# A change to a kernel

A Trainium2 kernel in Tile. Each change is traced through the code before it is run; then its result is given, and at the end why.

## The inputs

From the reference program:

~~~python
D_MODEL = 1024
BATCH = 1
SEQ = 1024
DEPTH = 2
N_MIXERS = 2
HEAD_DIM_A = 64
DIL_GROUPS = ((128, 1), (512, 4), (2048, 16))
HEADS_PER_GROUP_A = 6
N_HEADS_A = HEADS_PER_GROUP_A * len(DIL_GROUPS)
WIDTH_A = N_HEADS_A * HEAD_DIM_A
N_BUCKETS = 32
T5_MAX_DISTANCE = 1024
N_HEADS_B = 16
QK_NOPE_DIM = 64
QK_ROPE_DIM = 32
V_HEAD_DIM = 64
Q_LORA_RANK = 256
KV_LORA_RANK = 128
WIDTH_B = N_HEADS_B * V_HEAD_DIM
IN_B = Q_LORA_RANK + KV_LORA_RANK + QK_ROPE_DIM + WIDTH_B
ROPE_THETA = 10000.0
Q_BLOCK = 128
DEPTH_A = (DEPTH + N_MIXERS - 1) // N_MIXERS
DEPTH_B = DEPTH // N_MIXERS
DEEPNORM_ALPHA = (2.0 * DEPTH) ** 0.25
DEEPNORM_BETA = (8.0 * DEPTH) ** -0.25
LN_EPS = 1e-5
RMS_EPS = 1e-6
NEG_INF = -1e30
DA_HEADS = 4
DA_QK_DIM = 64
DA_V_DIM = 2 * DA_QK_DIM
DA_ROT_DIM = DA_QK_DIM // 4
ROPE_THETA_2 = 500000.0
RET_HEADS = 4
RET_QK_DIM = 32
RET_V_DIM = 2 * RET_QK_DIM
RET_THETA = 10000.0
RET_CHUNK = 128
POOL_GROUPS = 4
POOL_DIM = 64
IN_WIDTH = 2560
D_FF = 2816
def setup_inputs(seed=0):
    out = dict(first_inputs(seed))
    for name, value in second_inputs(seed + 1).items():
        if name != "x":
            out[name + "_2"] = value
    return out
def setup_inputs(seed=0):
    import zlib
    import numpy as np
    out = dict(_drawn_inputs(seed))
    spreads = {}
    factors = {'rel_bias': 8.0, 'ada_b': 8.0, 'b_q_norm': 8.0, 'b_w_uq': 7.866, 'b_kv_norm': 8.0}
    for name, (base, spread) in spreads.items():
        noise = np.random.default_rng([zlib.crc32(name.encode()), seed]).standard_normal(out[name].shape)
        drawn = base * np.exp(spread * noise) if base else spread * noise
        out[name] = __import__('jax').numpy.asarray(drawn.astype(out[name].dtype))
    for name, factor in factors.items():
        out[name] = (out[name] * factor).astype(out[name].dtype)
    return out
~~~

## The kernel

This version passes the check below. Parts that the changes do not touch are left out, as marked.

~~~python
# ... lines 1 to 3 stand in the diff
import concourse.bass as bass
import concourse.bacc as bacc
import concourse.tile as tile
from concourse import bass_utils, mybir
from concourse.masks import make_identity
F32 = mybir.dt.float32
F32R = mybir.dt.float32r
I32 = mybir.dt.int32
AF = mybir.ActivationFunctionType
OP = mybir.AluOpType
AX = mybir.AxisListType
PSUM = bass.MemoryType.PSUM
DRAM = bass.MemoryType.DRAM
P = 128
S = 1024
D = 1024
NT = 8
KT = 8
NEG = -1e30
WA = 1152
DILS = (1, 4, 16)
ALPHA = 4.0 ** 0.25
HB = 16
IN_B = 1440
DFF = 2816
NCT = DFF // P
def host_constants():
# ... lines 31 to 33 left out
    for g, dil in enumerate(DILS):
        for i in range(512):
            off = i - 255
            if abs(off) > 64:
                oh[32, g, i] = 1.0
                continue
            rel = off * dil
# ... lines 41 to 76 left out
    cm = np.where(idx[None, :] <= idx[:, None], 0.0, NEG).astype(f)
# ... lines 78 to 85 left out
class UT:
    def __init__(self, k, name):
        self.hi = [k.ut.tile([P, 4, KT, P], F32R, tag=f"uh{h}", name=f"uh{h}_{name}") for h in range(2)]
        self.lo = [k.ut.tile([P, 4, KT, P], F32R, tag=f"ul{h}", name=f"ul{h}_{name}") for h in range(2)]
    def rhs(self, part, half, kt):
        return (self.hi if part == 0 else self.lo)[half][:, :, kt, :]
    def lhs(self, part, t, kt):
        return (self.hi if part == 0 else self.lo)[t // 4][:, t % 4, kt, :]
class Pools:
    def __init__(self, rest, tags):
        self.rest, self.tags = rest, tags
    def tile(self, shape, dtype, **kw):
        return self.tags.get(kw.get("tag"), self.rest).tile(shape, dtype, **kw)
class TagPool:
    def __init__(self, k, ctx, name, bufs, side):
        self.k, self.ctx, self.name, self.bufs, self.side, self.pools = k, ctx, name, bufs, side, {}
    def reserve(self, *tags):
        for t in tags:
            self.pools[t] = self.k.pool(self.ctx, f"{self.name}_{t}", bufs=self.bufs, side=self.side)
    def tile(self, shape, dtype, **kw):
        t = kw.get("tag") or kw["name"]
        if t.startswith("dconst"):
            return self.pools["dconst"].tile(shape, dtype, **kw)
        if t not in self.pools:
            self.reserve(t)
        return self.pools[t].tile(shape, dtype, **kw)
PASSES = ((1, 0), (0, 0), (0, 1))
class Kern:
    def __init__(self, nc, tc, ins, out):
        self.nc, self.tc, self.i, self.out = nc, tc, ins, out
        self.n = 0
        self.ready = {}
        self.pin = False
        self.ps = Pools(None, {})
    def mm(self, *args, **kw):
        ins = self.nc.tensor.matmul(*args, **kw)
        if self.pin:
            self.tc.keep_in_program_order(ins)
    def tr(self, *args):
        ins = self.nc.tensor.transpose(*args)
        if self.pin:
            self.tc.keep_in_program_order(ins)
    def nm(self, s):
        self.n += 1
        return f"{s}_{self.n}"
    def pool(self, ctx, name, bufs=1, space=None, side="left"):
        kw = {} if space is None else {"space": space}
        if space != DRAM:
            kw["side"] = side
        return ctx.enter_context(self.tc.tile_pool(name=self.nm(name), bufs=bufs, **kw))
    def tags(self, ctx, name, bufs=1, side="left"):
# ... lines 137 to 141 left out
    def pp(self, tag, bufs, shape=None):
        return self.ps.tile(shape or [P, 512], F32, tag=tag, bufs=bufs, name=self.nm(tag))
    def raw(self, shape=None):
        return self.wr.tile(shape or [P, 1024], F32, tag="wr", bufs=5, name=self.nm("wr"))
    def split(self, hi, lo, src, scale=None):
        nc = self.nc
        if scale is None:
            nc.scalar.copy(hi, src)
            nc.vector.tensor_tensor(lo, src, hi.bitcast(F32), OP.subtract)
        else:
            nc.scalar.mul(hi, src, scale)
            nc.vector.scalar_tensor_tensor(lo, src, scale, hi.bitcast(F32), OP.mult, OP.subtract)
    def wsplit(self, hi, lo, raw, eng=None, cut=1):
        self.nc.vector.tensor_copy(hi, raw)
        n = hi.shape[-1] // cut
        for c in range(cut):
            cs = slice(c * n, (c + 1) * n)
            (eng or self.nc.gpsimd).tensor_tensor(lo[..., cs], raw[..., cs], hi[..., cs].bitcast(F32), OP.subtract)
    def bcast_load(self, dst, row):
        self.nc.sync.dma_start(dst, row.partition_broadcast(P))
    def load_w(self, pool, w, c0, n, kts=KT, tag="w", bufs=None, dve=0, cut=1):
        nc = self.nc
        step = min(kts, max(1, 1024 // n))
        res = []
        kw = {} if bufs is None else {"bufs": bufs}
        for k0 in range(0, kts, step):
            m = min(step, kts - k0)
            r = self.raw([P, step, n])
            nc.sync.dma_start(r[:, :m], w[k0 * P:(k0 + m) * P, c0:c0 + n].rearrange("(k p) n -> p k n", p=P))
            hi = pool.tile([P, step, n], F32R, tag=tag + "h", name=self.nm(tag + "h"), **kw)
            lo = pool.tile([P, step, n], F32R, tag=tag + "l", name=self.nm(tag + "l"), **kw)
            eng = nc.vector if dve and (k0 // step) % dve == 0 else nc.gpsimd
            self.wsplit(hi[:, :m], lo[:, :m], r[:, :m], eng, cut)
            res += [(hi[:, j], lo[:, j]) for j in range(m)]
        return res
# ... lines 177 to 188 stand in the diff
        for kt in range(kts):
            for a, b in PASSES:
                self.mm(ps, lhs(b, kt), w[kt][a][:, cols], start=(m == 0), stop=(m == 3 * kts - 1))
                m += 1
    def transposes(self, dst, src, n):
        for k in range(n):
            self.tr(dst[:, k], src[:, k * P:(k + 1) * P], self.ident)
    def to_T(self, src, ut, t):
        for h in range(2):
            ps = self.pp("t", 2, [P, 4, P])
            self.transposes(ps, src[:, h * 512:(h + 1) * 512], 4)
            ks = slice(h * 4, h * 4 + 4)
            self.split(ut.hi[t // 4][:, t % 4, ks], ut.lo[t // 4][:, t % 4, ks], ps)
    def rsqrt(self, y, v, pool, src=None, mul=1.0, eps=0.0):
        nc = self.nc
        t = pool.tile(list(v.shape), F32, tag="rs", bufs=4, name=self.nm("rs"))
        yi = y.bitcast(I32)
        if src is not None:
            nc.vector.tensor_scalar(v, src, mul, eps, OP.mult, OP.add)
        nc.vector.tensor_scalar(yi, v.bitcast(I32), 1, None, OP.arith_shift_right)
        if v.shape[-1] == 1 and len(v.shape) == 2:
            m = pool.tile(list(v.shape), F32, tag="rs2", bufs=4, name=self.nm("rs"))
            nc.vector.tensor_scalar(m, v, -0.5, None, OP.mult)
            nc.vector.tensor_scalar(yi, yi, -1, 0x5F3759DF, OP.mult, OP.add)
            for _ in range(3):
# ... lines 214 to 217 left out
        for _ in range(3):
# ... lines 219 to 221 left out
    def silu2(self, out, src, tmp):
        self.nc.scalar.activation(tmp, src, AF.Tanh, scale=0.5)
        self.nc.vector.scalar_tensor_tensor(out, tmp, 1.0, src, OP.add, OP.mult)
    def rms_rstd(self, src, n, eps, junk, pool):
        nc = self.nc
        ss = pool.tile([P, 1], F32, tag="ss", bufs=4, name=self.nm("ss"))
        nc.scalar.activation(junk, src, AF.Square, accum_out=ss)
# ... lines 229 to 232 left out
    def setup(self, ctx):
        nc = self.nc
        self.cp = self.pool(ctx, "const")
        self.wr = self.pool(ctx, "wraw")
        self.ut = self.pool(ctx, "ut")
        self.dr = self.pool(ctx, "dram", space=DRAM)
        self.ident = self.cp.tile([P, P], F32, name="ident")
        make_identity(nc, self.ident)
        self.xs = [self.dr.tile([S, D], F32, name=f"xs{j}") for j in range(2)]
        self.modd = self.dr.tile([4, 1024], F32, name="modd")
    def transposed_columns(self, dst, rows_ap, nrow, pool):
        nc = self.nc
        t = pool.tile([nrow, P], F32, tag="tc", bufs=2, name=self.nm("tc"))
        nc.sync.dma_start(t, rows_ap)
        ps = self.pp("t", 2)
        self.tr(ps[:, :nrow], t, self.ident[:nrow, :nrow])
        nc.vector.tensor_copy(dst, ps[:, :nrow])
    def phase_A(self, x_in):
        nc, i = self.nc, self.i
        with ExitStack() as ctx:
            self.wp = self.tags(ctx, "wp", bufs=3)
            ut = UT(self, "a")
            cs = self.cp.tile([P, KT], F32, name="cs")
            tvd = self.dr.tile([18, 512], F32, name="tvd")
            tbd = self.dr.tile([18, P, 512], F32, name="tbd")
            with ExitStack() as c0:
                tp = self.tags(c0, "a0", side="right")
                self.psum(c0, "txm")
                c8 = tp.tile([P, KT], F32, name="c8")
# ... lines 262 to 265 left out
                for t in range(NT):
                    xt = tp.tile([P, D], F32, tag="xt", bufs=4, name=self.nm("xt"))
                    nc.scalar.dma_start(xt, x_in[t * P:(t + 1) * P, :])
                    for h in range(2):
                        ps = self.pp("x", 4, [P, 4, P])
                        self.transposes(ps, xt[:, h * 512:(h + 1) * 512], 4)
                        dst = xT[:, h * 4:h * 4 + 4, t * P:(t + 1) * P]
                        if h:
                            nc.scalar.copy(dst, ps)
                        else:
                            nc.vector.tensor_copy(dst, ps)
# ... lines 277 to 281 left out
                cz = tp.tile([P, KT + 1, 256], F32, name="cz")
                nc.gpsimd.memset(cz, 0.0)
                for kt in range(KT + 1):
                    nc.gpsimd.tensor_copy(cz[:, kt, ::17], (cs[:, kt:kt + 1] if kt < KT else self.ones).to_broadcast([P, 16]))
                acc = tp.tile([P, 2, 1024], F32, name="acc")
                mp = self.pp("m", 1, [16, P])
                self.ready[0] = self.load_w(self.wp, i["a_w_in"][0], 0, P)
                def add_rows(j, kt, src, start=False, stop=False):
                    for q in range(8):
                        c = j * 8 + q
                        self.mm(mp, cz[:, kt, c * 16:c * 16 + 16], src[:, q * P:(q + 1) * P],
                                         start=start and c == 0, stop=stop and c == 15)
                KD = 6
                for kt in range(KT):
                    for j in range(2):
# ... lines 297 to 300 left out
                        elif kt == 0:
                            nc.vector.tensor_scalar(acc[:, j], r, cs[:, 0:1], None, OP.mult)
                        else:
                            nc.vector.scalar_tensor_tensor(acc[:, j], r, cs[:, kt:kt + 1], acc[:, j], OP.mult, OP.add)
                for j in range(2):
                    add_rows(j, KT, acc[:, j], stop=True)
                row = tp.tile([16, P], F32, name="row")
                nc.vector.tensor_copy(row, mp)
                mt = self.pp("t", 2)
                self.tr(mt[:, :16], row, self.ident[:16, :16])
                nc.vector.tensor_tensor(mc, mc, mt[:, :16], OP.add)
                for kt in range(KT):
                    xm = tp.tile([P, S], F32, tag="xt", bufs=4, name=self.nm("xm"))
                    nc.vector.tensor_scalar(xm, xT[:, kt], mc[:, 8 + kt:9 + kt], mc[:, kt:kt + 1], OP.mult, OP.add)
                    for h in range(2):
                        hs = slice(h * 512, (h + 1) * 512)
                        nc.scalar.activation(ut.hi[h][:, :, kt], xT[:, kt, hs], AF.Identity,
                                             bias=mc[:, kt:kt + 1], scale=mc[:, 8 + kt:9 + kt])
                        eng = nc.gpsimd if h and kt % 2 else nc.vector
                        eng.tensor_tensor(ut.lo[h][:, :, kt], xm[:, hs].rearrange("p (t n) -> p t n", n=P),
                                          ut.hi[h][:, :, kt].bitcast(F32), OP.subtract)
# ... lines 322 to 324 left out
                nc.vector.memset(rb[32:33, :], NEG)
                nc.scalar.dma_start(rb[:32, :], i["rel_bias"])
                tvs = []
                for g in range(3):
                    ps = self.pp("x", 4)
                    self.mm(ps[:6, :], rb[:, g * 6:(g + 1) * 6], oh[:, g, :], start=True, stop=True)
                    tvs.append(tp.tile([6, 512], F32, tag="tv", bufs=3, name=self.nm("tv")))
                    nc.vector.tensor_copy(tvs[g], ps[:6, :])
                for g in range(3):
                    nc.sync.dma_start(tvd[g * 6:(g + 1) * 6, :], tvs[g])
                    nc.sync.dma_start(tbd[g * 6:(g + 1) * 6],
                                      tvd[g * 6:(g + 1) * 6, None, :].to_broadcast([6, P, 512]))
            self.psum(ctx, "tg")
            c1 = ExitStack()
            self.psum(c1, "", "so")
            ag = self.tags(ctx, "ag")
            lp = Pools(self.tags(c1, "al", side="right"), {t: ag for t in ("sg", "wb", "xs", "o")})
            yT = self.dr.tile([WA, S], F32, name="yTa")
            std = self.dr.tile([3, S, 12], F32, name="std")
            wtd = self.dr.tile([3, 3, 2, S], F32, name="wtd")
# ... lines 345 to 391 stand in the diff
            r = self.raw()
            nc.sync.dma_start(r, i["ada_w"][layer, kt * P:(kt + 1) * P, part * 1024:(part + 1) * 1024])
            if kt == 0:
# ... lines 395 to 400 stand in the diff
            qs = slice(q * 512, (q + 1) * 512)
            ps = self.pp("t", 2)
            self.mm(ps[:1], self.ones, acc[:, qs], start=True, stop=True)
            if part == 1:
                nc.vector.scalar_tensor_tensor(ab[:, qs], ps[:1], 1.0, ab[:, qs], OP.add, OP.add)
            else:
# ... lines 407 to 413 stand in the diff
        def perm(ap):
            return ap.rearrange("p (i d) -> p d i", d=dil)
        def flat(ap):
# ... lines 417 to 496 stand in the diff
                                                   OP.mult, OP.add)
                else:
# ... lines 499 to 550 stand in the diff
        nc.sync.dma_start(st, std[hp].rearrange("(t p) (a g s) -> p t a g s", p=P, a=2, g=3))
        mn = lp.tile([P, NT, 2], F32, tag="st1", bufs=1, name=self.nm("st1"))
        e = lp.tile([P, NT, 2, 3], F32, tag="st2", bufs=1, name=self.nm("st2"))
        z = lp.tile([P, NT, 2, 3], F32, tag="st3", bufs=1, name=self.nm("st3"))
        zz = lp.tile([P, NT, 2], F32, tag="st4", bufs=1, name=self.nm("st4"))
        nc.vector.tensor_reduce(mn, st[:, :, :, :, 0], AX.X, OP.min)
        for g in range(3):
            nc.vector.tensor_tensor(e[:, :, :, g], mn, st[:, :, :, g, 0], OP.subtract)
        nc.scalar.activation(e, e, AF.Exp)
        for g in range(3):
            nc.vector.tensor_tensor(z[:, :, :, g], e[:, :, :, g], st[:, :, :, g, 1], OP.mult)
        nc.vector.tensor_reduce(zz, z, AX.X, OP.add)
        nc.vector.reciprocal(zz, zz)
        for g in range(3):
            nc.vector.tensor_tensor(z[:, :, :, g], e[:, :, :, g], zz, OP.mult)
        for g in range(3):
            for a in range(2):
                nc.sync.dma_start(wtd[hp, g, a, :].rearrange("(t p) -> p t", p=P), z[:, :, a, g])
    def rope_pairs(self, eng, a, b, cos, sin, pool, shp):
# ... lines 570 to 576 left out
    def phase_B(self, ut):
        nc, i = self.nc, self.i
        w_in = i["b_w_in"][0]
        sgd = self.dr.tile([1024, S], F32, name="sgd")
        yT = self.dr.tile([1024, S], F32, name="yTb")
        rd = self.dr.tile([HB, S], F32, name="rdb")
        with ExitStack() as ctx:
            kp = self.tags(ctx, "bk")
            cr = ExitStack()
            rp = self.tags(cr, "bl", side="right")
            lat = [rp.tile([P, 3, S], F32R, name=self.nm("lat")) for _ in range(2)]
            kbuf = [[kp.tile([96, S], F32R, name=self.nm("kb")) for _ in range(2)] for _ in range(4)]
            rope = kp.tile([P, NT, 2, 16], F32, name="rope32")
            nc.sync.dma_start(rope, i["k_rope32"])
            with ExitStack() as c1:
                gp = self.tags(c1, "b1g", bufs=2)
                c0 = ExitStack()
                lp = self.tags(c0, "b1", side="right")
                self.psum(c1, "tn", "g")
# ... lines 596 to 598 left out
                w = self.load_w(lp, w_in, 0, 416, tag="wb", bufs=4)
                for t in range(NT):
                    ps = self.pp("n", 2)
                    self.gemm_N(ps[:, :416], w, slice(0, 416), lambda b, kt: ut.lhs(b, t, kt))
# ... lines 603 to 606 left out
                    for j, (a, n) in enumerate(((0, 256), (256, 128))):
                        nc.scalar.activation(junk[:, :n], ps[:, a:a + n], AF.Square, accum_out=ss[:, j:j + 1])
                        nc.vector.tensor_scalar(ss[:, j:j + 1], ss[:, j:j + 1], 1.0 / n, 1e-6, OP.mult, OP.add)
                    self.rsqrt(rr, ss, lp)
                    for j, (a, n) in enumerate(((0, 256), (256, 128))):
                        nc.vector.scalar_tensor_tensor(c[:, a:a + n], ps[:, a:a + n], rr[:, j:j + 1], gq[:, a:a + n],
                                                       OP.mult, OP.mult)
                    nc.scalar.copy(c[:, 384:416], ps[:, 384:416])
# ... lines 615 to 618 left out
                    self.tr(tp[:32, 3, :], c[:, 384:416], self.ident)
                    ts = slice(t * P, (t + 1) * P)
                    self.split(lat[0][:, :, ts], lat[1][:, :, ts], tp[:, :3])
                    self.split(kbuf[0][0][64:96, ts], kbuf[0][1][64:96, ts], tp[:32, 3])
                c0.close()
                for j in range(8):
                    ps = [self.pp("g", 4) for _ in range(2)]
                    self.gemm_T(self.load_w(gp, w_in, 416 + j * P, P), ut, ps)
                    sg = gp.tile([P, S], F32, tag="sg", bufs=1, name=self.nm("sg"))
                    for h in range(2):
                        th = gp.tile([P, 512], F32, tag="th", bufs=2, name=self.nm("th"))
# ... lines 630 to 635 left out
            parts = [(list(range(a, b)), yb[a:b]) for a, b in ((0, 4), (4, 6), (6, 7), (7, 8))]
            ct = ExitStack()
# ... lines 638 to 640 left out
            with ExitStack() as c2:
                tail = self.mla_heads(c2, cr, lat, kbuf, rope, sgd, yT, rd, begin_tail)
        return self.tail_finish(ct, tail, parts[1:], i["b_w_out"][0], self.xs[0], 1)
    def mla_heads(self, ctx, cr, lat, kbuf, rope, sgd, yT, rd, begin_tail):
        nc, i = self.nc, self.i
        lp = self.tags(ctx, "b2")
# ... lines 647 to 651 left out
        def quad_w(qd):
# ... lines 653 to 659 left out
            vt = self.ut.tile([P, NT, 4, P], F32R, tag=("uh1", "ul1")[qd % 2], name=self.nm("v"))
            quad[qd] = (qr, wv, vt, wq)
        def quad_q(qd, t, ps):
            qr, _, _, wq = quad[qd]
# ... lines 664 to 668 left out
        def quad_v(qd, t, ps):
            _, wv, vt, _ = quad[qd]
# ... lines 671 to 674 left out
        def pair_k(qd, pr, half):
            wv = quad[qd][1]
            hs = slice(half * 512, (half + 1) * 512)
# ... lines 678 to 680 left out
            for a in range(2):
                kb = kbuf[pr * 2 + a]
                self.split(kb[0][0:64, hs], kb[1][0:64, hs], ps[a * 64:(a + 1) * 64])
        def pair_o(j):
            sg = lp.tile([P, S], F32, tag="sgb", bufs=1, name=self.nm("sg"))
            nc.sync.dma_start(sg, sgd[j * P:(j + 1) * P, :])
            pair[j] = (sg, lp.tile([P, S], F32, tag="ob", bufs=2, name=self.nm("o")))
        def head_qT(head, h):
            if h == 0:
                head_q[head] = [lp.tile([96, NT, P], F32R, tag=n, bufs=2, name=self.nm(n)) for n in ("qh", "ql")]
            qh, ql = head_q[head]
# ... lines 692 to 696 left out
        def scores(n):
            head, t = divmod(n, NT)
            if t == 0:
                stats[head] = lp.tile([P, NT], F32, tag="smb", bufs=2, name=self.nm("sm"))
            qh, ql = head_q[head]
            kh, kl = kbuf[head % 4]
            sp = self.pp("s", 2, [P, 1024])
            for half in range(2):
                hs = slice(half * 512, (half + 1) * 512)
                for m, (x, y) in enumerate(((ql, kh), (qh, kh), (qh, kl))):
                    self.mm(sp[:, hs], x[:, t, :], y[:, hs], start=(m == 0), stop=(m == 2))
            nm = lp.tile([P, 1], F32, tag="nmb", bufs=4, name=self.nm("nm"))
            nc.vector.tensor_reduce(nm, sp, AX.X, OP.max, negate=True)
            pe = lp.tile([P, S], F32, tag="pe", bufs=2, name=self.nm("pe"))
            nc.scalar.activation(pe, sp, AF.Exp, bias=nm, accum_out=stats[head][:, t:t + 1])
            probs[n] = pe
        def transpose(n):
            qp = n // 2
            if n % 2 == 0:
                outs[qp] = self.ut.tile([P, 2, KT, 256], F32R, tag=("uh0", "ul0")[qp % 2], name=self.nm("pt"))
            pt, pe = outs[qp], probs.pop(n)
            qs = slice(n % 2 * P, (n % 2 + 1) * P)
            for h in range(2):
                tp = self.pp("t", 2, [P, 4, P])
                self.transposes(tp, pe[:, h * 512:(h + 1) * 512], 4)
                ks = slice(h * 4, h * 4 + 4)
                self.split(pt[:, 0, ks, qs], pt[:, 1, ks, qs], tp)
        def values(qp, part):
            head = qp // 4
            hq, a = head % 4, head % 2
            pt, vt, o = outs[qp], quad[head // 4][2], pair[head // 2][1]
# ... lines 728 to 742 left out
        def finish(head):
            sm = stats.pop(head)
            nc.vector.tensor_scalar(sm, sm, 2.0, None, OP.mult)
            nc.vector.reciprocal(sm, sm)
            nc.sync.dma_start(rd[head].rearrange("(t p) -> p t", p=P), sm)
            if head % 2:
                j = head // 2
                sg, o = pair.pop(j)
                rb = self.raw()
                for b in range(2):
                    nc.sync.dma_start(rb[b * 64:(b + 1) * 64, :], rd[j * 2 + b].partition_broadcast(64))
                nc.gpsimd.tensor_tensor(sg, sg, rb, OP.mult)
                nc.gpsimd.tensor_tensor(o, o, sg, OP.mult)
                nc.sync.dma_start(yT[j * P:(j + 1) * P, :], o)
# ... lines 757 to 764 left out
        self.pin = True
        for n in range(NQ + 4):
            head, t = divmod(n, NT)
# ... lines 768 to 773 left out
            more = head + 2 < HB and qd * 4 + 4 < HB
# ... lines 775 to 794 left out
            if n == NQ - NT - 1:
                tail = begin_tail()
        self.pin = False
# ... lines 798 to 801 left out
        for n, kt in enumerate(kts):
# ... lines 803 to 808 left out
    def tail_begin(self, ctx, parts, w_out, layer, eng):
        pool = self.tags(ctx, "fe", side="right")
        if layer == 0:
            self.psum(ctx, "", "y")
        gate = self.raw()
        self.bcast_load(gate, self.modd[0] if layer == 0 else self.modd[3])
        w = self.tail_weights(pool, w_out, [k for ks, _ in parts for k in ks], gate, eng)
        return pool, gate, w, parts
    def tail_finish(self, ctx, early, late, w_out, x_res, layer):
        nc, i = self.nc, self.i
        ut = UT(self, f"n{layer}")
# ... lines 820 to 895 left out
        w_in = i["w_in_2"][l]
# ... lines 897 to 921 left out
                yy = self.wr.tile([P, 2, 4, P], F32R, tag="wr", bufs=5, name=self.nm("wr"))
# ... lines 923 to 971 left out
        qk = lp.tile([P, NT, 256], F32, name="rqk")
        sg = lp.tile([P, NT, 256], F32, name="rsg")
# ... lines 974 to 1001 left out
        for half in range(2):
# ... lines 1003 to 1067 left out
        rs = lp.tile([P, NT, 4], F32, name=self.nm("rrs"))
# ... lines 1069 to 1077 left out
    def diff_attention(self, dp, wn, l, ut, w_in, mixd, late_pool, begin_tail, more_tail):
# ... lines 1079 to 1099 left out
        vs = []
# ... lines 1101 to 1108 left out
        lp = late_pool()
# ... lines 1110 to 1121 left out
        def project(n):
            h, t = divmod(n, NT)
            ps = self.pp("g", 2)[:, :256]
            self.gemm_N(ps, wq[h], slice(0, 256), lambda b, kt: ut.lhs(b, t, kt))
            c = dp.tile([P, 6, 64], F32, tag="dc", bufs=3, name=self.nm("dc"))
            nc.scalar.mul(c[:, 0:2].rearrange("p a b -> p (a b)"), ps[:, :P], 0.125)
            nc.scalar.copy(c[:, 2:].rearrange("p (a e) b -> p a e b", a=2),
                           ps[:, P:].rearrange("p (a b) -> p a b", a=2)[:, :, None, :].to_broadcast([P, 2, 2, 64]))
            self.rope_pairs(nc.gpsimd, c[:, :, 0:8], c[:, :, 8:16],
                            rope[:, t, 0, None, :].to_broadcast([P, 6, 8]),
                            rope[:, t, 1, None, :].to_broadcast([P, 6, 8]), dp, [P, 6, 8])
            raw_qk[n] = c
# ... lines 1134 to 1152 left out
        def scores(n, m):
            h, t = divmod(n, NT)
            W = (t + 1) * P
# ... lines 1156 to 1179 left out
        def transpose(n, half):
            t = n % NT
            if half * 4 > t:
                return
            m = min(4, t + 1 - half * 4)
            hi, lo = (lp.tile([P, 4, P], F32R, tag=f"dp{x}{half}", bufs=1, name=self.nm("dp")) for x in "hl")
            tp = self.pp("t", 2, [P, 4, P])
            self.transposes(tp, ex[n][0][0][:, half * 512:], m)
            self.split(hi[:, :m], lo[:, :m], tp[:, :m])
            pt.setdefault(n, []).extend((hi[:, j], lo[:, j]) for j in range(m))
# ... lines 1190 to 1208 left out
        def finish(n):
            h, t = divmod(n, NT)
            if n >= 0 and t % 4 == 3:
                oa, ss = oas.pop(n // 4)
                rr = lp.tile([P, 4], F32, tag="drr", bufs=2, name=self.nm("drr"))
                nc.vector.tensor_scalar(ss, ss, 1.0 / P, 1e-6, OP.mult, OP.add)
                self.rsqrt(rr, ss, lp)
                for j in range(4):
                    nc.vector.scalar_tensor_tensor(oa[:, j], oa[:, j], rr[:, j:j + 1], gs, OP.mult, OP.mult)
                nc.sync.dma_start(mixd[(t - 3) * P:(t + 1) * P, h * P:(h + 1) * P].rearrange("(t p) n -> p t n", p=P), oa)
        NQ = 4 * NT
        load_qk(0)
        self.pin = True
# ... lines 1222 to 1244 left out
        self.pin = False
# ... lines 1246 to 1260 left out
        ut = UT(self, f"m{l}")
        w_early, _, raws, ys = early
# ... lines 1263 to 1325 left out
    def phase_mlp(self, l, ut, x_res, last):
        nc, i = self.nc, self.i
        G = 2
# ... lines 1329 to 1421 left out
        ut, xd = k.phase_A(ins["x"][0])
# ... lines 1423 to 1425 left out
        ut, xd = k.phase_B(ut)
# ... lines 1427 to 1445 left out
    res = bass_utils.run_bass_kernel_spmd(nc, [arrays], core_ids=[0])
    return np.asarray(res.results[0]["out"]).reshape(1, S, D)
~~~

## The check

Each version is built for the chip and then run in the instruction-level simulator with its race detector on. The run must end, and the outputs must be finite and agree with the reference within bounds. A version can fail by a data race, a semaphore race, a deadlock, NaN or inf, wrong values, a read of memory that it has not written, or a refusal by the build. The simulator fills memory that was never written with NaN and refuses most reads of bytes that still belong to an earlier tile. Tile gives a tile its slot at its first write; tiles of one tag take their slots in the order in which the code first writes them, while other ready work may be reordered; a deadlock over slots is found when the kernel is built.

## Change 1, to the kernel above

~~~diff
--- before.py
+++ after.py
@@ -1,3 +1,4 @@
+import itertools
 import math
 from contextlib import ExitStack, contextmanager
 import numpy as np
@@ -177,12 +178,13 @@
     def gemm_T(self, w, ut, out, cols=slice(0, P)):
         nc = self.nc
         for half in range(2):
-            n = 0
-            for kt in range(KT):
-                for a, b in PASSES:
-                    self.mm(out[half], w[kt][a][:, cols], ut.rhs(b, half, kt),
-                                     start=(n == 0), stop=(n == 3 * KT - 1))
-                    n += 1
+            self.gemm_T_half(w, ut, half, out[half], cols)
+    def gemm_T_half(self, w, ut, half, ps, cols=slice(0, P)):
+        n = 0
+        for kt in range(KT):
+            for a, b in PASSES:
+                self.mm(ps, w[kt][a][:, cols], ut.rhs(b, half, kt), start=(n == 0), stop=(n == 3 * KT - 1))
+                n += 1
     def gemm_N(self, ps, w, cols, lhs, kts=KT):
         nc = self.nc
         m = 0
@@ -345,47 +347,86 @@
             parts = [([3 * g + hp for g in range(3)], yT.rearrange("(g h p) n -> h g p n", g=3, p=P)[hp])
                      for hp in range(3)]
             w_in = i["a_w_in"][0]
-            mod_jobs = [(0, 2), (1, 0), (1, 1), (1, 2)]
-            for hp in range(3):
-                os = []
-                for g in range(3):
-                    os.append(self.dil_group(lp, ut, w_in, hp, g, tbd, std))
-                    if mod_jobs:
-                        self.mod_job(lp, cs, *mod_jobs.pop(0))
-                self.dil_weights(lp, hp, std, wtd)
-                if hp == 1:
-                    self.load_conv(lp)
-                gws = [self.load_w(self.wp, w_in, 3 * WA + g * 384 + hp * P, P) for g in range(3)]
-                if hp == 2:
-                    c1.close()
-                    ct = ExitStack()
-                    tail = self.tail_begin(ct, parts[:2], i["a_w_out"][0], 0, nc.vector)
-                for g in range(3):
-                    c0 = g * 384 + hp * P
-                    ps = [self.pp("g", 2) for _ in range(2)]
-                    self.gemm_T(gws[g], ut, ps)
-                    sg = lp.tile([P, S], F32, tag="sg", bufs=2, name=self.nm("sg"))
-                    for h in range(2):
-                        hs = slice(h * 512, (h + 1) * 512)
-                        th = lp.tile([P, 512], F32, tag="xs", bufs=3, name=self.nm("th"))
-                        self.silu2(sg[:, hs], ps[h], th)
-                    wb = lp.tile([P, S], F32, tag="wb", bufs=1, name=self.nm("wb"))
-                    for a in range(2):
-                        nc.sync.dma_start(wb[a * 64:(a + 1) * 64, :], wtd[hp, g, a, :].partition_broadcast(64))
-                    nc.vector.tensor_tensor(sg, sg, wb, OP.mult)
-                    nc.gpsimd.tensor_tensor(sg, sg, os[g], OP.mult)
-                    nc.sync.dma_start(yT[c0:c0 + P, :], sg)
+            groups = [(hp, g) for hp in range(3) for g in range(3)]
+            qkv = {}
+            fills = {j: self.dil_project(lp, ut, w_in, *groups[j], qkv) for j in range(9)}
+            for _ in fills[0]:
+                pass
+            mods = [(0, 2), (1, 0), (1, 1), (1, 2)]
+            conv = self.load_conv(lp)
+            self.pin = True
+            os, pend = {}, []
+            def step(job):
+                if job:
+                    job.scores()
+                if pend:
+                    pend[0].transpose()
+                yield
+                if pend:
+                    pend.pop().values()
+                if job:
+                    pend.append(job)
+            for j, (hp, g) in enumerate(groups):
+                jobs = self.dil_batches(lp, hp, g, tbd, std, qkv[j], os)
+                more = [fills[j + 1]] if j < 8 else []
+                if hp and g == 0:
+                    more = [self.dil_gate(lp, ut, w_in, hp - 1, gg, os, wtd, yT) for gg in range(3)] + more
+                if j == 3:
+                    more.append(conv)
+                steps = {0: 7, 1: 7, 2: 7, 3: 21, 6: 13}.get(j, 7 if j < 8 else 0)
+                more = itertools.chain(*more)
+                done = 0
+                acc = self.mod_sum(lp, cs, *mods[j]) if j < len(mods) else None
+                for m, job in enumerate(jobs):
+                    for _ in step(job):
+                        while done * len(jobs) < steps * (m + 1):
+                            next(more, None)
+                            done += 1
+                    if m == 0 and hp and g == 0:
+                        self.dil_weights(lp, hp - 1, std, wtd)
+                for _ in more:
+                    pass
+                if acc is not None:
+                    self.mod_row(lp, acc, *mods[j])
+            for _ in step(None):
+                pass
+            self.dil_weights(lp, 2, std, wtd)
+            self.pin = False
+            c1.close()
+            ct = ExitStack()
+            tail = self.tail_begin(ct, parts[:2], i["a_w_out"][0], 0, nc.vector)
+            for g in range(3):
+                for _ in self.dil_gate(lp, ut, w_in, 2, g, os, wtd, yT):
+                    pass
         return self.tail_finish(ct, tail, parts[2:], i["a_w_out"][0], x_in, 0)
+    def dil_gate(self, lp, ut, w_in, hp, g, os, wtd, yT):
+        nc = self.nc
+        c0 = g * 384 + hp * P
+        w = self.load_w(self.wp, w_in, 3 * WA + c0, P)
+        ps = [self.pp("g", 2) for _ in range(2)]
+        sg = lp.tile([P, S], F32, tag="sg", bufs=2, name=self.nm("sg"))
+        for h in range(2):
+            self.gemm_T_half(w, ut, h, ps[h])
+            th = lp.tile([P, 512], F32, tag="xs", bufs=3, name=self.nm("th"))
+            self.silu2(sg[:, h * 512:(h + 1) * 512], ps[h], th)
+            yield
+        wb = lp.tile([P, S], F32, tag="wb", bufs=1, name=self.nm("wb"))
+        for a in range(2):
+            nc.sync.dma_start(wb[a * 64:(a + 1) * 64, :], wtd[hp, g, a, :].partition_broadcast(64))
+        nc.vector.tensor_tensor(sg, sg, wb, OP.mult)
+        nc.gpsimd.tensor_tensor(sg, sg, os[hp, g], OP.mult)
+        nc.sync.dma_start(yT[c0:c0 + P, :], sg)
     def load_conv(self, lp):
         i = self.i
         self.cw = []
         for l in range(2):
             cw = self.cp.tile([P, 4, 2 * NCT], F32, name=f"cw{l}")
-            for j in range(3):
-                self.transposed_columns(cw[:, j], i["conv_w_2"][l, j].rearrange("(c p) -> c p", p=P), 2 * NCT, lp)
-            self.transposed_columns(cw[:, 3], i["conv_b_2"][l].rearrange("(c p) -> c p", p=P), 2 * NCT, lp)
             self.cw.append(cw)
-    def mod_job(self, lp, cs, layer, part):
+            for j in range(4):
+                row = i["conv_w_2"][l, j] if j < 3 else i["conv_b_2"][l]
+                self.transposed_columns(cw[:, j], row.rearrange("(c p) -> c p", p=P), 2 * NCT, lp)
+                yield
+    def mod_sum(self, lp, cs, layer, part):
         nc, i = self.nc, self.i
         acc = lp.tile([P, 1024], F32, tag="wb", bufs=1, name=self.nm("macc"))
         for kt in range(KT):
@@ -395,6 +436,9 @@
                 nc.vector.tensor_scalar(acc, r, cs[:, 0:1], None, OP.mult)
             else:
                 nc.vector.scalar_tensor_tensor(acc, r, cs[:, kt:kt + 1], acc, OP.mult, OP.add)
+        return acc
+    def mod_row(self, lp, acc, layer, part):
+        nc, i = self.nc, self.i
         ab = lp.tile([1, 1024], F32, tag="sg", bufs=2, name=self.nm("mab"))
         nc.sync.dma_start(ab, i["ada_b"][layer, None, part * 1024:(part + 1) * 1024])
         for q in range(2):
@@ -407,7 +451,7 @@
                 nc.vector.tensor_tensor(ab[:, qs], ps[:1], ab[:, qs], OP.add)
         slot = {(0, 2): 0, (1, 0): 1, (1, 1): 2, (1, 2): 3}[(layer, part)]
         nc.sync.dma_start(self.modd[slot, None, :], ab)
-    def dil_group(self, lp, ut, w_in, hp, g, tbd, std):
+    def dil_project(self, lp, ut, w_in, hp, g, res):
         nc = self.nc
         dil = DILS[g]
         c0 = g * 384 + hp * P
@@ -417,80 +461,117 @@
             return ap.rearrange("p (d i) -> p d i", d=dil)
         hl = S // dil // 2
         halves = [slice(0, hl), slice(hl, 2 * hl)]
-        def project(wc):
+        out = res[hp * 3 + g] = []
+        def project(wc, evac):
             w = self.ready.pop(wc + c0, None) or self.load_w(self.wp, w_in, wc + c0, P)
-            ps = [self.pp("g", 2) for _ in range(2)]
-            self.gemm_T(w, ut, ps)
-            return ps
-        qk = []
+            for h in range(2):
+                ps = self.pp("g", 2)
+                self.gemm_T_half(w, ut, h, ps)
+                evac(h, perm(ps))
+                yield
         for nme, wc in (("q", 0), ("k", WA)):
-            ps = project(wc)
             if g == 2:
                 t = lp.tile([P, S], F32, tag=nme + "h", bufs=2, name=self.nm(nme + "f"))
-                for h in range(2):
-                    if nme == "q":
-                        nc.scalar.copy(flat(t)[:, :, halves[h]], perm(ps[h]))
-                    else:
-                        nc.vector.tensor_copy(flat(t)[:, :, halves[h]], perm(ps[h]))
-                qk.append((t, None))
+                out.append((t, None))
+                copy = nc.scalar.copy if nme == "q" else nc.vector.tensor_copy
+                yield from project(wc, lambda h, ps: copy(flat(t)[:, :, halves[h]], ps))
             else:
                 hi = lp.tile([P, S], F32R, tag=nme + "h", bufs=2, name=self.nm(nme + "h"))
                 lo = lp.tile([P, S], F32R, tag=nme + "l", bufs=2, name=self.nm(nme + "l"))
-                for h in range(2):
-                    self.split(flat(hi)[:, :, halves[h]], flat(lo)[:, :, halves[h]], perm(ps[h]))
-                qk.append((hi, lo))
-        ps = project(2 * WA)
+                out.append((hi, lo))
+                yield from project(wc, lambda h, ps: self.split(flat(hi)[:, :, halves[h]], flat(lo)[:, :, halves[h]], ps))
         vt = lp.tile([P, S], F32, tag="vt", bufs=1, name=self.nm("vt"))
-        for h in range(2):
-            nc.scalar.copy(flat(vt)[:, :, halves[h]], perm(ps[h]))
+        yield from project(2 * WA, lambda h, ps: nc.scalar.copy(flat(vt)[:, :, halves[h]], ps))
         vh = lp.tile([P, NT, P], F32R, tag="vh", bufs=2, name=self.nm("vh"))
         vl = lp.tile([P, NT, P], F32R, tag="vl", bufs=2, name=self.nm("vl"))
+        out.append((vh, vl))
         for h in range(2):
             tp = self.pp("t", 2, [P, 4, P])
             self.transposes(tp, vt[:, h * 512:(h + 1) * 512], 4)
             self.split(vh[:, h * 4:h * 4 + 4], vl[:, h * 4:h * 4 + 4], tp)
-        (qh, ql), (kh, kl) = qk
-        o = lp.tile([P, S], F32, tag="o", bufs=3, name=self.nm("o"))
-        for a in range(2):
-            head = g * 6 + hp * 2 + a
-            r0 = a * 64
-            T = lp.tile([P, 384], F32, tag="T", bufs=2, name=self.nm("T"))
-            src = tbd[head]
-            nc.sync.dma_start(T, bass.AP(src.tensor, src.offset + 127, [[511, P], [1, 384]]))
-            if g == 2:
-                nc.vector.memset(T[0:64, 192:256], NEG)
-                nc.vector.memset(T[64:128, 128:192], NEG)
-            bat = []
-            if g == 0:
-                bat.append((64, 128, [(0, 0, 64), (960, 896, 0)], [T[0:64, 128:256], T[0:64, 64:192]]))
-                for j0 in (1, 3, 5, 7):
-                    js = [j for j in (j0, j0 + 1) if j < 8]
-                    bat.append((128, 256, [(128 * j - 64, 128 * j - 128, 128 * j) for j in js], [T[:, 64:320]]))
-            elif g == 1:
-                for qt in range(2):
-                    bs = T[:, 128:384] if qt == 0 else T[:, 0:256]
-                    for ph in (0, 2):
-                        bat.append((128, 256, [(p * 256 + qt * P, p * 256, p * 256 + qt * P)
-                                               for p in (ph, ph + 1)], [bs]))
-            else:
-                for j0 in (0, 4):
-                    bat.append((128, 128, [(j * P, j * P, j * P) for j in range(j0, j0 + 4)], [T[:, 128:256]]))
-            nmx = lp.tile([P, 9], F32, tag="nmx", bufs=2, name=self.nm("nmx"))
-            sm = lp.tile([P, 9], F32, tag="sm", bufs=2, name=self.nm("sm"))
-            ops = self.pp("o", 1, [P, 1024])
-            col = 0
-            for rows, wd, tl, bias in bat:
+        yield
+    def dil_batches(self, lp, hp, g, tbd, std, qkv, os):
+        nc = self.nc
+        dil = DILS[g]
+        kern = self
+        def perm(ap):
+            return ap.rearrange("p (i d) -> p d i", d=dil)
+        def flat(ap):
+            return ap.rearrange("p (d i) -> p d i", d=dil)
+        o = os[hp, g] = lp.tile([P, S], F32, tag="o", bufs=3, name=self.nm("o"))
+        class Head:
+            def __init__(self, a):
+                self.a, self.r0 = a, a * 64
+                T = lp.tile([P, 384], F32, tag="T", bufs=2, name=kern.nm("T"))
+                src = tbd[g * 6 + hp * 2 + a]
+                nc.sync.dma_start(T, bass.AP(src.tensor, src.offset + 127, [[511, P], [1, 384]]))
+                if g == 2:
+                    nc.vector.memset(T[0:64, 192:256], NEG)
+                    nc.vector.memset(T[64:128, 128:192], NEG)
+                bat = []
+                if g == 0:
+                    bat.append((64, 128, [(0, 0, 64), (960, 896, 0)], [T[0:64, 128:256], T[0:64, 64:192]]))
+                    for j0 in (1, 3, 5, 7):
+                        js = [j for j in (j0, j0 + 1) if j < 8]
+                        bat.append((128, 256, [(128 * j - 64, 128 * j - 128, 128 * j) for j in js], [T[:, 64:320]]))
+                elif g == 1:
+                    for qt in range(2):
+                        bs = T[:, 128:384] if qt == 0 else T[:, 0:256]
+                        for ph in (0, 2):
+                            bat.append((128, 256, [(p * 256 + qt * P, p * 256, p * 256 + qt * P)
+                                                   for p in (ph, ph + 1)], [bs]))
+                else:
+                    for j0 in (0, 4):
+                        bat.append((128, 128, [(j * P, j * P, j * P) for j in range(j0, j0 + 4)], [T[:, 128:256]]))
+                self.nmx = lp.tile([P, 9], F32, tag="nmx", bufs=2, name=kern.nm("nmx"))
+                self.sm = lp.tile([P, 9], F32, tag="sm", bufs=2, name=kern.nm("sm"))
+                self.ops = None
+                col = 0
+                self.jobs = []
+                for n, b in enumerate(bat):
+                    self.jobs.append(Job(self, col, n == len(bat) - 1, *b))
+                    col += len(b[2])
+            def finish(self):
+                ops, a, nmx, sm = self.ops, self.a, self.nmx, self.sm
+                orow = o[self.r0:self.r0 + 64, :]
+                if g == 0:
+                    nc.scalar.mul(orow[:, 0:960], ops[:64, 64:1024], 0.5)
+                    nc.vector.tensor_scalar(orow[:, 960:1024], ops[:64, 0:64], 0.5, None, OP.mult)
+                else:
+                    nc.scalar.mul(perm(orow), flat(ops[:64, :]), 0.5)
+                for sidx, tl_ in ((0, nmx), (1, sm)):
+                    c = a * 6 + g * 2 + sidx
+                    dst = std[hp]
+                    if g == 0:
+                        nc.sync.dma_start(dst[0:64, c:c + 1], tl_[:64, 0:1])
+                        nc.sync.dma_start(dst[960:1024, c:c + 1], tl_[:64, 1:2])
+                        nc.sync.dma_start(dst[64:960, c].rearrange("(t p) -> p t", p=P), tl_[:, 2:9])
+                    elif g == 1:
+                        for qt in range(2):
+                            nc.sync.dma_start(dst[qt * 512:(qt + 1) * 512, c].rearrange("(p h) -> p h", h=4),
+                                              tl_[:, qt * 4:qt * 4 + 4])
+                    else:
+                        v = dst[:, c].rearrange("(p j e) -> e p j", e=2, j=8)
+                        for e in range(2):
+                            nc.sync.dma_start(v[e], tl_[e * 64:(e + 1) * 64, 0:8])
+        class Job:
+            def __init__(self, head, col, last, rows, wd, tl, bias):
+                self.head, self.col, self.last, self.rows, self.wd, self.tl, self.bias = head, col, last, rows, wd, tl, bias
+                self.nblk = wd // P
+            def scores(self):
+                rows, wd, tl, bias, col, hd = self.rows, self.wd, self.tl, self.bias, self.col, self.head
+                (qh, ql), (kh, kl) = qkv[:2]
+                rs = slice(hd.r0, hd.r0 + 64)
                 nb = len(tl)
-                sp = self.pp("s", 2, [P, 512 // wd, wd])
+                sp = kern.pp("s", 2, [P, 512 // wd, wd])
                 for j, (q0, k0, _) in enumerate(tl):
                     if g == 2:
-                        self.mm(sp[:rows, j, :], qh[r0:r0 + 64, q0:q0 + rows], kh[r0:r0 + 64, k0:k0 + wd],
-                                         start=True, stop=True)
+                        kern.mm(sp[:rows, j, :], qh[rs, q0:q0 + rows], kh[rs, k0:k0 + wd], start=True, stop=True)
                     else:
                         for n, (x, y) in enumerate(((ql, kh), (qh, kh), (qh, kl))):
-                            self.mm(sp[:rows, j, :], x[r0:r0 + 64, q0:q0 + rows],
-                                             y[r0:r0 + 64, k0:k0 + wd], start=(n == 0), stop=(n == 2))
-                xs = lp.tile([P, 512 // wd, wd], F32, tag="xs", bufs=3, name=self.nm("xs"))
+                            kern.mm(sp[:rows, j, :], x[rs, q0:q0 + rows], y[rs, k0:k0 + wd],
+                                    start=(n == 0), stop=(n == 2))
+                xs = self.xs = lp.tile([P, 512 // wd, wd], F32, tag="xs", bufs=3, name=kern.nm("xs"))
                 if len(bias) == 1:
                     nc.vector.scalar_tensor_tensor(xs[:rows, :nb], sp[:rows, :nb], 0.125,
                                                    bias[0][:, None, :].to_broadcast([rows, nb, wd]),
@@ -499,52 +580,38 @@
                     for j in range(nb):
                         nc.vector.scalar_tensor_tensor(xs[:rows, j], sp[:rows, j], 0.125, bias[j],
                                                        OP.mult, OP.add)
-                nc.vector.tensor_reduce(nmx[:rows, col:col + nb], xs[:rows, :nb], AX.X, OP.max, negate=True)
+                nc.vector.tensor_reduce(hd.nmx[:rows, col:col + nb], xs[:rows, :nb], AX.X, OP.max, negate=True)
                 for j in range(nb):
-                    nc.scalar.activation(xs[:rows, j], xs[:rows, j], AF.Exp, bias=nmx[:rows, col + j:col + j + 1],
-                                         accum_out=sm[:rows, col + j:col + j + 1])
-                nblk = wd // P
-                tpz = self.pp("t", 2, [P, 4, P])
+                    nc.scalar.activation(xs[:rows, j], xs[:rows, j], AF.Exp, bias=hd.nmx[:rows, col + j:col + j + 1],
+                                         accum_out=hd.sm[:rows, col + j:col + j + 1])
+            def transpose(self):
+                rows, nb, nblk = self.rows, len(self.tl), self.nblk
+                tp = kern.pp("t", 2, [P, 4, P])
                 for j in range(nb):
                     for b in range(nblk):
-                        self.tr(tpz[:, j * nblk + b, :rows], xs[:rows, j, b * P:(b + 1) * P],
-                                            self.ident[:rows, :rows])
-                pth = lp.tile([P, 4, P], F32R, tag="pth", bufs=2, name=self.nm("pth"))
-                ptl = lp.tile([P, 4, P], F32R, tag="ptl", bufs=2, name=self.nm("ptl"))
+                        kern.tr(tp[:, j * nblk + b, :rows], self.xs[:rows, j, b * P:(b + 1) * P],
+                                kern.ident[:rows, :rows])
+                self.ph = lp.tile([P, 4, P], F32R, tag="pth", bufs=2, name=kern.nm("pth"))
+                self.pl = lp.tile([P, 4, P], F32R, tag="ptl", bufs=2, name=kern.nm("ptl"))
                 m = nb * nblk
-                self.split(pth[:, :m, :rows], ptl[:, :m, :rows], tpz[:, :m, :rows])
-                for j, (q0, k0, op) in enumerate(tl):
+                kern.split(self.ph[:, :m, :rows], self.pl[:, :m, :rows], tp[:, :m, :rows])
+            def values(self):
+                hd, rows, nblk = self.head, self.rows, self.nblk
+                vh, vl = qkv[2]
+                if hd.ops is None:
+                    hd.ops = kern.pp("o", 1, [P, 1024])
+                vs = slice(hd.r0, hd.r0 + 64)
+                for j, (q0, k0, op) in enumerate(self.tl):
                     n = 0
                     for b in range(nblk):
                         kb = k0 // P + b
-                        vs = slice(r0, r0 + 64)
-                        for x, y in ((vl, pth), (vh, pth), (vh, ptl)):
-                            self.mm(ops[:64, op:op + rows], x[:, kb, vs], y[:, j * nblk + b, :rows],
-                                             start=(n == 0), stop=(n == 3 * nblk - 1))
+                        for x, y in ((vl, self.ph), (vh, self.ph), (vh, self.pl)):
+                            kern.mm(hd.ops[:64, op:op + rows], x[:, kb, vs], y[:, j * nblk + b, :rows],
+                                    start=(n == 0), stop=(n == 3 * nblk - 1))
                             n += 1
-                col += nb
-            orow = o[r0:r0 + 64, :]
-            if g == 0:
-                nc.scalar.mul(orow[:, 0:960], ops[:64, 64:1024], 0.5)
-                nc.vector.tensor_scalar(orow[:, 960:1024], ops[:64, 0:64], 0.5, None, OP.mult)
-            else:
-                nc.scalar.mul(perm(orow), flat(ops[:64, :]), 0.5)
-            for sidx, tl_ in ((0, nmx), (1, sm)):
-                c = a * 6 + g * 2 + sidx
-                dst = std[hp]
-                if g == 0:
-                    nc.sync.dma_start(dst[0:64, c:c + 1], tl_[:64, 0:1])
-                    nc.sync.dma_start(dst[960:1024, c:c + 1], tl_[:64, 1:2])
-                    nc.sync.dma_start(dst[64:960, c].rearrange("(t p) -> p t", p=P), tl_[:, 2:9])
-                elif g == 1:
-                    for qt in range(2):
-                        nc.sync.dma_start(dst[qt * 512:(qt + 1) * 512, c].rearrange("(p h) -> p h", h=4),
-                                          tl_[:, qt * 4:qt * 4 + 4])
-                else:
-                    v = dst[:, c].rearrange("(p j e) -> e p j", e=2, j=8)
-                    for e in range(2):
-                        nc.sync.dma_start(v[e], tl_[e * 64:(e + 1) * 64, 0:8])
-        return o
+                if self.last:
+                    hd.finish()
+        return [job for a in range(2) for job in Head(a).jobs]
     def dil_weights(self, lp, hp, std, wtd):
         nc = self.nc
         st = lp.tile([P, NT, 2, 3, 2], F32, tag="st", bufs=1, name=self.nm("st"))
~~~

### Trace

1. Hunks in order.
 - `import itertools`: a name only.
 - `gemm_T` is split into `gemm_T_half`. Shapes, flags and PASSES order are unchanged.
 - `phase_A` loop: `groups`, `qkv`, generators `fills`, `conv`, `self.pin = True`, software pipeline `step`, gates of hp-1 interleaved into group (hp, 0), `mod_sum` before the jobs and `mod_row` after them. Tags `wb` (bufs 1), `sg` (2), `xs` (3), `o` (3), PSUM `g` (2), `t` (2), `s` (2), `o` (1).
 - `dil_gate`: generator; reads `wtd[hp, g, a]`, writes `wb`, `sg`, `yT`.
 - `load_conv`: generator of 8 yields.
 - `mod_job` is split, so `acc` (tag `wb`) now lives across a whole group.
 - `dil_group` becomes `dil_project` (7 yields) and `dil_batches` (Head, Job).

2. `gemm_T_half`: n runs 0 to 23, with start at n = 0 and stop at `n == 3 * KT - 1` = 23. In `dil_project` and `dil_gate` each half has its own PSUM tile, so the groups do not share a bank. Same sums as before; nothing arises here.

3. `dil_project`: could the lambdas bind late to the wrong `t`, `hi`, `lo` or `copy`? Each `yield from project(...)` is exhausted before the names are rebound, so q's evacuations use q's tiles. `out` gets (q), (k), (vh, vl), and `qkv[j]` is looked up only after `for _ in more: pass` of the previous group, or after the drain of `fills[0]` for j = 0. The keys exist. Closed.

4. Pipeline: for job m, `step` issues scores(m), transpose(m-1), yields, then values(m-1). A head's `finish` runs in the values of its last job. The last job of group j-1 therefore finishes in m = 0 of group j, after the yield. `std[hp-1]` is complete in code only there, which is why `if m == 0 and hp and g == 0: self.dil_weights(...)` stands after the inner loop.

5. Does any gate read `wtd` before that call? Take j = 3, hp = 1, g = 0. `more` is three gates, fill 4 and conv; steps = 3*2 + 7 + 8 = 21. Jobs for g = 0 are 1 + 4 = 5 per head, so 10. At m = 0 the test is `done * 10 < 21`: done = 0, 1 and 2 pass (0, 10, 20), so `next(more)` runs three times.
 - Call 1 reaches the yield after half 0 of gate 0.
 - Call 2 reaches the yield after half 1.
 - Call 3 resumes after it: `nc.sync.dma_start(wb[...], wtd[0, 0, a, :].partition_broadcast(64))`, the products, the `yT` store, then half 0 of gate 1.
 All that precedes `dil_weights(lp, 0, ...)` in code. Nothing has written `wtd` yet, so the load has no producer and the later write only follows it. That is a real fault: a read of DRAM bytes never written. For j = 6, steps = 13: done = 0 and 1 pass (0, 10), two calls only, so there the third call falls in m = 1, after `dil_weights(lp, 1, ...)`. Only j = 3 is hit.

6. The slot of tag `wb`, bufs 1. For j = 0, 1 and 2 no gate is in `more`, so `acc` holds the only slot for the group and `mod_row` releases it at the end. For j = 3, `len(mods)` = 4, so `acc = self.mod_sum(lp, cs, 1, 2)` is first written before any job, and is last read by `self.mm(ps[:1], self.ones, acc[:, qs], ...)` in `mod_row`, after `for _ in more: pass`. Inside the same group three gates each take a `wb` tile. What lets gate 0's `wb` in? Only the release of `acc`, hence the `mod_row` matmuls.

7. Can those matmuls run early? `self.pin` is True, and `mm` calls `self.tc.keep_in_program_order(ins)` on each. By that call they stand on TensorE behind every matmul of group 3's jobs, gates and fill 4. The Trainium skill's PSUM page has MATMULs starting and completing in program order as well, so no queue effect lifts one past another.

8. Do the intervening matmuls depend on gate 0's `wb`? Follow `sg`, bufs 2.
 - Gate 0 writes `sg` slot A; it is freed after `nc.sync.dma_start(yT[...], sg)`, which needs `tensor_tensor(sg, sg, wb)`, which needs `wb`.
 - Gate 1 writes `sg` slot B; its finish needs the second `wb`.
 - Gate 2's `silu2(sg[:, ...], ps[0], th)` needs a third `sg`, so it waits for slot A.
 - Gate 2 holds both PSUM `g` buffers (`[self.pp("g", 2) for _ in range(2)]`), since `silu2` is their last reader.
 - Fill 4's first `ps = self.pp("g", 2)` then waits, and its first matmul with it.
 - `mod_row`'s matmuls stand after that one.
 The cycle: `wb` of gate 0, `acc` release, `mod_row` matmul, fill 4 matmul, PSUM `g`, gate 2 `silu2`, `sg` slot A, gate 0 product, `wb` of gate 0.

9. A second ring through tag `o`, bufs 3: o(0,0), o(0,1) and o(0,2) hold all slots. `o` for (1, 0) is first written in head 0's `finish`, and needs gate 0's `nc.gpsimd.tensor_tensor(sg, sg, os[0, 0], OP.mult)`, again behind `wb`. Head 0's PSUM `ops` (bufs 1) stays held, so head 1's value matmuls block TensorE before `mod_row`. Does reordering of other ready work help? No: the order of first writes within `wb` is fixed with `acc` ahead, and TensorE is pinned.

10. In the earlier code `mod_job` filled and read `acc` in one call and the gates came after all its jobs of that hp, so a `wb` tile was never waited for by work ahead of `acc`'s reader.

11. Remaining places. The GpSimd ops touch SBUF only. `c1.close()` comes after `dil_weights(lp, 2)`, and the last gates use only `sg`, `wb`, `xs`, `o`, which map to `ag`, plus PSUM `g`. The last gates run with the pin off and no `acc` live, so they close. `load_conv` uses PSUM `t`, read at once by its copy. The body of `keep_in_program_order` is unseen; its name is what step 7 uses.

12. Weighing. Two faults sit in group 3. The slot cycle holds on every schedule and is met when the slots are assigned, at build. The unwritten `wtd` read would show only when that DMA is executed, or if the builder objects to a read without a producer while tracing, which no printed line shows. The forecast is a deadlock over the `wb`, `sg` and PSUM `g` slots, with the unwritten read as the second candidate.

Verdict before the run: it deadlocks (chance of passing: 3 in 100).

### Result

The version deadlocked.

~~~text
DeadlockException: Deadlock detected!
Tile tc_489_2880 (needed by I-2881, InstDMACopy from kernel.py::248) is waiting for a slot of tag 'tc' of pool 'al_tc_479' (bufs=2); all of that tag's slots are held by tc_478_2842, tc_481_2847.
Tile T_515_2995 (needed by I-2996, InstDMACopy from kernel.py::507) is waiting for a slot of tag 'T' of pool 'al_T_119' (bufs=2); all of that tag's slots are held by T_366_2146, T_369_2150.
Tile wb_394_2264 (needed by I-2265, InstDMACopy from kernel.py::415) is waiting for a slot of tag 'wb' of pool 'ag_wb_128' (bufs=1); all of that tag's slots are held by macc_372_2154.
Tile sg_424_2423 (needed by I-2450, InstTensorScalarPtr from kernel.py::226) is waiting for a slot of tag 'sg' of pool 'ag_sg_214' (bufs=2); all of that tag's slots are held by sg_391_2209, sg_400_2278.
Tile g_439_2520 (needed by I-2521, InstMatmult from kernel.py::122) is waiting for a slot of tag 'g' of pool 'psg_85' (bufs=2); all of that tag's slots are held by g_422_2421, g_423_2422.
Tile wh_528_3025 (needed by I-3027, InstTensorCopy from kernel.py::156) is waiting for a slot of tag 'wh' of pool 'wp_wh_46' (bufs=3); all of that tag's slots are held by wh_437_2516, wh_449_2611, wh_460_2701.
Tile wr_623_3698 (needed by I-3699, InstDMACopy from kernel.py::171) is waiting for a slot of tag 'wr' of pool 'wraw_2' (bufs=5); all of that tag's slots are held by wr_527_3023, wr_544_3151, wr_560_3276, wr_599_3503, wr_611_3603.
If the tiles on a line above must be live at the same time, raise bufs= for their tag or give some of them another tag.
  line 1511, in kernel: with tile.TileContext(nc) as tc:
~~~

## Trying a fix

Steps 6 to 8: `wb_394_2264` waits on `macc_372_2154`, `sg_424_2423` on `sg_391_2209`, `g_439_2520` on gate 2's `g_422_2421`. The sum must avoid groups holding gates, so group 4 takes it. Step 5's early `wtd` read needs the gates held until `dil_weights`.

~~~diff
--- before.py
+++ after.py
@@ -353,5 +353,5 @@
             for _ in fills[0]:
                 pass
-            mods = [(0, 2), (1, 0), (1, 1), (1, 2)]
+            mods = {0: (0, 2), 1: (1, 0), 2: (1, 1), 4: (1, 2)}
             conv = self.load_conv(lp)
             self.pin = True
@@ -377,8 +377,8 @@
                 more = itertools.chain(*more)
                 done = 0
-                acc = self.mod_sum(lp, cs, *mods[j]) if j < len(mods) else None
+                acc = self.mod_sum(lp, cs, *mods[j]) if j in mods else None
                 for m, job in enumerate(jobs):
                     for _ in step(job):
-                        while done * len(jobs) < steps * (m + 1):
+                        while (m or g or not hp) and done * len(jobs) < steps * (m + 1):
                             next(more, None)
                             done += 1
~~~

Groups 3 and 6 now hold no `acc`, so each gate's `wb` waits only for an earlier product. At m = 0 they draw no fill, so `dil_weights` precedes every `wtd` read. Group 3 catches up with five calls at m = 1, and gate 0 frees its `o` slot before head 0's `finish` at m = 5. Group 4's `acc` follows gate 2's `wb`. Space is unchanged by the patch; the remaining risk is an unprinted pool or a fault that the deadlock hid. Chance of passing: 85 in 100.

The patched version passed the check.

The run confirms that the deadlock is gone; the patched version was not run on a chip. It cures the ring. Neither hunk was run alone, so no run shows the guard's need; it rests on step 5's count. The guard moves the `next` calls of m = 0 in groups 3 and 6 to m = 1; the two of group 6 were harmless. "must avoid" is too strong: a separate tag would also break the ring. "waits only for an earlier product" is false: gate 0's `wb` follows an `acc`.

## Why change 1 failed

The deciding rule, from the slot lines of the message and the pinning in `mm`: a slot's releasing reader must not be pinned behind work that waits for the slot. Before the change `mod_job` filled and read `acc` in one call, ahead of any later gate, so the one `wb` buffer was enough.

On a chip. The build stops while the instructions are being ordered, so no program exists and nothing reaches a chip.

The trace in hindsight. The forecast was right, by the right cause: steps 6 to 8 decided it. Step 11 is false in "the last gates use only `sg`, `wb`, `xs`, `o`": `load_w` there also takes `wh`, `wl` and `wr`. Step 5's read of unwritten `wtd` at j = 3 was never run; its counts of calls hold, and the patched version lacks the read. Step 9's ring through `o` is not in the message: fill 4 starts in m = 2, head 0's `finish` in m = 5. Step 7 rested on the unseen body of `keep_in_program_order`, and its "every matmul of group 3's jobs" is too wide: the transposes and value matmuls of the last job are issued in m = 0 of group 4, after `mod_row`. The ring does not use them.

To carry over. When a change interleaves generators under pinned TensorE order, check for every tile held across the interleaving that no work pinned ahead of its last reader waits, directly or through other slots, for the slot it holds. Also count the `next` calls made before a producer such as `dil_weights` is issued.
